# A change to a kernel

A Trainium2 kernel in Tile. Each change is traced through the code before it is run; then its result is given, and at the end why.

## The inputs

From the reference program:

~~~python
D_MODEL = 1024
BATCH = 1
SEQ = 1024
DEPTH = 1
GRID_W = 64
CTX_LEN = 256
RMS_EPS = 1e-6
SHORT_CONV = 3
D_HYENA = 512
HYENA_ORDER = 2
HYENA_EMB_BANDS = 16
HYENA_EMB_DIM = 1 + 2 * HYENA_EMB_BANDS
HYENA_FILTER_HIDDEN = 64
HYENA_DECAY_TARGET = 1e-2
HYENA_MIN_DECAY = math.log(HYENA_DECAY_TARGET) / 1.5
HYENA_MAX_DECAY = math.log(HYENA_DECAY_TARGET) / 0.3
MLSTM_HEADS = 4
MLSTM_HEAD_DIM = 128
D_MLSTM = MLSTM_HEADS * MLSTM_HEAD_DIM
MLSTM_CHUNK = 128
N_BRANCHES = 2
HY_COLS = (HYENA_ORDER + 1) * D_HYENA
ML_COLS = 4 * D_MLSTM
GATE_COLS = 4 * MLSTM_HEADS
MERGE_COLS = N_BRANCHES * D_MODEL
ML_START = HY_COLS
GATE_START = ML_START + ML_COLS
MERGE_START = GATE_START + GATE_COLS
D_IN_PROJ = MERGE_START + MERGE_COLS
N_EXPERTS = 16
EC_CAPACITY_FACTOR = 2
D_FF_EXPERT = 2 * D_MODEL
kernel_name = 'hybrid_hyena_mlstm_ecmoe_dit_layer'
~~~

The reference program's inputs, by name, type and shape:

~~~text
x: float32 [1, 1024, 1024]
c: float32 [1, 1024]
ctx: float32 [1, 256, 1024]
c_ctx: float32 [1024]
w_ada: float32 [1, 1024, 6144]
b_ada: float32 [1, 6144]
norm_mix_g: float32 [1, 1024]
norm_ffn_g: float32 [1, 1024]
w_in: float32 [1, 1024, 5648]
b_in: float32 [1, 5648]
hy_conv: float32 [1, 3, 1536]
hy_f_w1: float32 [1, 33, 64]
hy_f_b1: float32 [1, 64]
hy_f_w2: float32 [1, 64, 64]
hy_f_b2: float32 [1, 64]
hy_f_w3: float32 [1, 64, 2048]
hy_skip: float32 [1, 2, 512]
ml_conv: float32 [1, 3, 1024]
ml_norm_g: float32 [1, 512]
w_branch_hy: float32 [1, 512, 1024]
w_branch_ml: float32 [1, 512, 1024]
w_out: float32 [1, 1024, 1024]
w_router: float32 [1, 1024, 16]
w_exp1: float32 [1, 16, 1024, 2048]
w_exp3: float32 [1, 16, 1024, 2048]
w_exp2: float32 [1, 16, 2048, 1024]
final_norm_g: float32 [1024]
~~~

## The kernel

This version passes the check below. Parts that the changes do not touch are left out, as marked.

~~~python
import math
from contextlib import ExitStack
import numpy as np
import concourse.bass as bass
import concourse.tile as tile
from concourse import mybir
from concourse._compat import with_exitstack
F32 = mybir.dt.float32
F32R = mybir.dt.float32r
I32 = mybir.dt.int32
U32 = mybir.dt.uint32
BF16 = mybir.dt.bfloat16
AF = mybir.ActivationFunctionType
OP = mybir.AluOpType
AX = mybir.AxisListType
PSUM = bass.MemoryType.PSUM
DRAM = bass.MemoryType.DRAM
D = 1024
L = 1024
LC = 256
DH = 512
NE = 16
CAP = 128
DFF = 2048
EPS = 1e-6
MAGIC = 12582912.0
TWO_PI_A = 6.28125
TWO_PI_B = 2.0 * math.pi - 6.28125
QSCALE = 128.0 ** -0.5
NEG = -(2.0 ** 60)
C_ID = 0
C_MF = 128
C_MB = 256
C_DF = 384
C_DB = 394
C_SEL = 404
C_SELT = 408
C_END = 448
def constants():
    f8 = np.float64
    order = np.concatenate([np.arange(0, L, 2), np.arange(1, L, 2)])
    t = np.linspace(0.0, 1.0, L, dtype=np.float32)[:, None]
    bands = np.linspace(1e-4, 15, 16, dtype=np.float32)[None, :]
    ang = (np.float32(2.0 * math.pi / L) * np.arange(L, dtype=np.float32)[:, None]) * bands
    z = np.concatenate([t, np.cos(ang), np.sin(ang)], axis=-1).astype(np.float32)
    zT = np.ascontiguousarray(z[order].T)
    deltas = np.abs(np.linspace(math.log(1e-2) / 1.5, math.log(1e-2) / 0.3, DH, dtype=np.float32))
    dec = np.exp(-t.astype(f8) * deltas.astype(f8)[None, :]).astype(np.float32)[order]
    ms = np.concatenate([np.arange(0, 512, 2), np.arange(1, 512, 2)])
    w = np.pi * np.outer(order.astype(f8), 2 * ms.astype(f8) + 1) / 2048.0
    ftab = np.stack([np.cos(w), np.sin(w)]).astype(np.float32)
    th = np.pi * np.outer(2 * ms.astype(f8) + 1, 2 * ms.astype(f8) + 1) / 4096.0
    pq = np.stack([np.cos(th) + np.sin(th), np.cos(th) - np.sin(th)]).astype(np.float32)
    cst = np.zeros((128, C_END), np.float32)
    cst[:, C_ID:C_ID + 128] = np.eye(128)
    s_, t_ = np.meshgrid(np.arange(128), np.arange(128), indexing="ij")
    cst[:, C_MF:C_MF + 128] = np.where(s_ <= t_, 0.0, NEG)
    cst[:, C_MB:C_MB + 128] = np.where(s_ >= t_, 0.0, NEG)
    fo = list(range(10))
    bo = [1, 0] + list(range(9, 1, -1))
    for p in range(40):
        cst[p, C_DF + fo.index(p // 4)] = 1.0
        cst[p, C_DB + bo.index(p // 4)] = 1.0
        cst[p, C_SEL + p % 4] = 1.0
        cst[p % 4, C_SELT + p] = 1.0
    return {"zT": zT, "dec": dec, "ftab": ftab, "pq": pq, "cst": cst}
@with_exitstack
def layer_kernel(ctx: ExitStack, tc: tile.TileContext, A: dict, out: bass.AP, dbg=None, stop=None):
    nc = tc.nc
    V, S, T, G, SY = nc.vector, nc.scalar, nc.tensor, nc.gpsimd, nc.sync
    A = dict(A)
    cp = ctx.enter_context(tc.tile_pool(name="const", bufs=1))
    wk = ctx.enter_context(tc.tile_pool(name="wk", bufs=2))
    pp = ctx.enter_context(tc.tile_pool(name="psum", bufs=8, space=PSUM))
    dr = ctx.enter_context(tc.tile_pool(name="dram", bufs=1, space=DRAM))
    def phase(st, name, side=None):
        pool = st.enter_context(tc.tile_pool(name=name, bufs=1, reuse_waits="tile", side=side))
        def alloc(shape, dt=F32, name=None, tag=None, bufs=1):
            return pool.tile(shape, dt, name=name, tag=tag or name, bufs=bufs)
        return alloc
    def ps(name="ps"):
        return pp.tile([128, 512], F32, name=name, tag="ps")
    def w2(shape, dt=F32, name="w"):
        return wk.tile(shape, dt, name=name, tag="w2", bufs=12)
    def sm(shape, name="sm"):
        return wk.tile(shape, F32, name=name, tag="sm", bufs=16)
    def sub_lo(lo, full, hi):
        V.tensor_tensor(lo, full, hi.bitcast(F32), op=OP.subtract)
    def split(hi, lo, src):
        S.copy(hi, src)
        sub_lo(lo, src, hi)
    def mm3(o, a, b, start, stop):
        T.matmul(o, a[0], b[0], start=start, stop=False)
        T.matmul(o, a[0], b[1], start=False, stop=False)
        T.matmul(o, a[1], b[0], start=False, stop=stop)
    def dump(name, ap):
        if dbg is not None and name in dbg:
            SY.dma_start(dbg[name], ap)
    def bcast_row(ap, n):
        return bass.AP(tensor=ap.tensor, offset=ap.offset, ap=[[0, 128], [1, n]])
    def flat(name):
        a = A[name]
        n = 1
        for s in a.shape:
            n *= s
        return bass.AP(tensor=a.tensor, offset=a.offset, ap=[[1, n]])
    def rows(name, off, n):
        f = flat(name)
        return bass.AP(tensor=f.tensor, offset=f.offset + off, ap=[[128, n], [1, 128]])
    x_d, ctx_d = A["x"][0], A["ctx"][0]
    w_in = A["w_in"][0]
    w_ada = A["w_ada"][0]
    K_d = dr.tile([2, 4, 512, 512], F32, name="K_d")
    eo_d = dr.tile([2, 4, 4, 128, 2, 128], F32, name="eo_d")
    x2c_d = dr.tile([512, 1024], F32, name="x2c_d")
    o_d = dr.tile([512, 1024], F32, name="o_d")
    ga_d = dr.tile([1024, 1024], F32, name="ga_d")
    mb_d = dr.tile([1024, 1024], F32, name="mb_d")
    k_d = dr.tile([10, 128, 4, 128], F32, name="k_d")
    q_d = dr.tile([10, 128, 4, 128], F32, name="q_d")
    v_d = dr.tile([1280, 512], F32, name="v_d")
    xn_d = dr.tile([1024, 1024], F32, name="xn_d")
    acc_d = dr.tile([1024, 1024], F32, name="acc_d")
    cst = cp.tile([128, C_END], F32, name="cst")
    SY.dma_start(cst, A["cst"])
    ident = cst[:, C_ID:C_ID + 128]
    R1 = w2([128, 128], name="R1")
    SY.dma_start(R1[0:48], rows("b_ada", 0, 48))
# ... lines 129 to 139 left out
    colv = cp.tile([128, 192], F32, name="colv")
# ... lines 141 to 145 left out
    def col(i):
        return colv[:, i:i + 1]
    one_t = cp.tile([128, 1], F32, name="one_t")
    V.memset(one_t, 1.0)
    idr = cp.tile([128, 128], F32R, name="idr")
    V.tensor_copy(idr, ident)
    onesr = cp.tile([128, 128], F32R, name="onesr")
    V.memset(onesr.bitcast(F32), 1.0)
    s_pad = cp.tile([128, 8, 32], F32, name="s_pad")
# ... lines 155 to 161 left out
    ada_d = dr.tile([2, 6144], F32, name="ada_d")
    adac = cp.tile([128, 3, 4, 4, 2], F32, name="adac")
# ... lines 164 to 185 left out
    def ada_col(which, r):
        g, q0 = which // 2, 2 * (which % 2)
        return adac[:, g, q0:q0 + 2, :, r]
    filt = {}
    def sine(dst, src, b):
        a = w2([64, 512], name="sn_a")
        V.tensor_scalar(a, src, b, None, op0=OP.add)
        k = w2([64, 512], name="sn_k")
        V.tensor_scalar(k, a, 1.0 / (2.0 * math.pi), MAGIC, op0=OP.mult, op1=OP.add)
        V.tensor_scalar(k, k, -MAGIC, None, op0=OP.add)
        V.scalar_tensor_tensor(a, k, -TWO_PI_A, a, op0=OP.mult, op1=OP.add)
        V.scalar_tensor_tensor(a, k, -TWO_PI_B, a, op0=OP.mult, op1=OP.add)
        V.tensor_scalar(a, a, 3.1415925, -3.1415925, op0=OP.min, op1=OP.max)
        S.activation(dst, a, AF.Sin)
    def filter_mlp(alA, alB):
        zt = alB([33, 1024], name="zt", tag="sset", bufs=8)
        SY.dma_start(zt, A["zT"])
        w1 = w2([33, 64], name="fw1")
        SY.dma_start(w1, A["hy_f_w1"][0])
# ... lines 205 to 207 left out
        for i, n in enumerate(("hy_f_b1", "hy_f_b2")):
            f = flat(n)
            SY.dma_start(bb[:, i:i + 1], bass.AP(tensor=f.tensor, offset=f.offset, ap=[[1, 64], [1, 1]]))
        w3 = [alB([64, 2, 512], name="fw3", tag="sset", bufs=8) for _ in range(2)]
        for o in range(2):
            SY.dma_start(w3[o], A["hy_f_w3"][0][:, o * 1024:(o + 1) * 1024].rearrange("p (d c) -> p d c", d=2))
        skip = alA([128, 2, 512], name="skip")
        SY.dma_start(skip.rearrange("p a b -> p (a b)"), bcast_row(flat("hy_skip"), 1024))
        h1 = alB([64, 1024], name="fh1", tag="sset", bufs=8)
        h2 = alB([64, 1024], name="fh2", tag="sset", bufs=8)
# ... lines 218 to 228 left out
        for o in range(2):
            sd = alB([64, 2, 512], name="w3sd", tag="sset", bufs=8)
            V.tensor_tensor(sd[:, 0, :], w3[o][:, 0, :], w3[o][:, 1, :], op=OP.add)
            V.tensor_tensor(sd[:, 1, :], w3[o][:, 0, :], w3[o][:, 1, :], op=OP.subtract)
            S.copy(whh[0:64, o], sd)
            S.copy(whh[64:128, o], sd)
            sub_lo(wll[:, o], sd, whh[0:64, o])
        S.copy(hl[0:64], h2)
        V.tensor_tensor(hl[64:128], h2, hl[0:64].bitcast(F32), op=OP.subtract)
        for o in range(2):
            p = ps()
            T.matmul(p, h2[:, 0:1].to_broadcast([64, 128]), w3[o][:, 1, :], start=True, stop=True)
            V.tensor_tensor(skip[:, o, :], skip[:, o, :], p, op=OP.subtract)
        S.mul(skip, skip, 1.0 / 2048.0)
        filt.update(hl=hl, whh=whh, wll=wll, skip=skip)
    def filter_tables(kind, al):
        th = []
        for i in range(2):
            hi = al([128, 4, 512], F32R, name=f"fthi{kind}", bufs=2)
            lo = al([128, 4, 512], F32R, name=f"ftlo{kind}", bufs=2)
            for j in range(4):
                raw = w2([128, 512], name="ftraw")
                r0 = (i * 4 + j) * 128
                SY.dma_start(raw, A["ftab"][kind, r0:r0 + 128, :])
                split(hi[:, j], lo[:, j], raw)
                yield
            th.append((hi, lo))
        filt["tab", kind] = th
    def filter_taps(u, al):
        kind, o, hf = u
        sets = [[al([128, 4, 256], F32R, name="fs", tag="sset", bufs=8) for _ in range(2)] for _ in range(2)]
        filt["taps", u] = sets
        hl, whh, wll = filt["hl"], filt["whh"], filt["wll"]
        cs = slice(hf * 256, (hf + 1) * 256)
        for j2 in range(4):
            p = ps()
# ... lines 265 to 269 left out
            f = w2([128, 2, 256], name="fsf")
            js = slice((j2 % 2) * 2, (j2 % 2) * 2 + 2)
            V.tensor_tensor(f, p.rearrange("p (j c) -> p j c", j=2), filt["dec"][j2 // 2][:, js, cs], op=OP.mult)
            hi, lo = sets[j2 // 2]
            split(hi[:, js], lo[:, js], f)
            yield
    def filter_dft(u):
        kind, o, hf = u
        cs = slice(hf * 256, (hf + 1) * 256)
        sets = filt["taps", u]
        r = 1.0 / 2048.0
        for mp in range(2):
# ... lines 282 to 303 left out
            for i in range(2):
                V.scalar_tensor_tensor(res[i], pv[1], sg[i], tmp, op0=OP.mult, op1=OP.add)
                G.dma_start(K_d[o, kind * 2 + i, mp * 256:(mp + 1) * 256, cs].rearrange("(m p) c -> p m c", p=128), res[i])
    def rsqrt(ss, n, inv):
        v = sm([128, n], name="rq_v")
        V.tensor_scalar(v, ss, inv, EPS, op0=OP.mult, op1=OP.add)
        r = sm([128, n], name="rq_r")
        S.activation(r, v, AF.Sqrt)
        V.reciprocal(r, r)
        V.tensor_tensor(v, v, r, op=OP.mult)
        V.tensor_tensor(v, v, r, op=OP.mult)
        V.tensor_scalar(v, v, -0.5, 1.5, op0=OP.mult, op1=OP.add)
        V.tensor_tensor(r, r, v, op=OP.mult)
        return r
    def rms_scale(xt, junk):
        ss = sm([128, 1], name="ss")
        S.activation(junk, xt, AF.Square, accum_out=ss)
        return rsqrt(ss, 1, 1.0 / D)
    def run(*gens):
        gens = [list(g) for g in gens]
        while gens:
            for g in list(gens):
                for _ in range(g[1]):
                    try:
                        next(g[0])
                    except StopIteration:
                        gens.remove(g)
                        break
# ... lines 332 to 337 left out
    filter_mlp(alA, alB)
    filt["dec"] = [alA([128, 4, 512], name="dec", bufs=2) for _ in range(2)]
    for i in range(2):
        SY.dma_start(filt["dec"][i], A["dec"][i * 512:(i + 1) * 512].rearrange("(j p) c -> p j c", p=128))
    ag0 = ada_group(0, lambda k: alada([128, 2048], name="wada", bufs=3))
    run((filter_tables(0, alC), 1))
# ... lines 344 to 355 left out
    AB = cp.tile([128, 2, 2, 8], F32, name="AB")
# ... lines 357 to 360 left out
    al1 = phase(sx1, "hx1", side="right")
    def normed_T(src, t0, n_tiles, r, hi_of, lo_of):
        n = n_tiles * 128
        xs = []
        for i in range(n_tiles):
            xt = al1([128, 1024], name="xt", bufs=4)
            SY.dma_start(xt, src[t0 + i * 128:t0 + (i + 1) * 128, :])
            xs.append(xt)
        for xt in xs:
            rs = rms_scale(xt, w2([128, 1024], BF16, name="junk"))
            V.tensor_scalar(xt, xt, rs, None, op0=OP.mult)
            yield
        for k in range(8):
            p = ps()
            for i, xt in enumerate(xs):
                T.transpose(p[:, i * 128:(i + 1) * 128], xt[:, k * 128:(k + 1) * 128], ident)
            hi, lo = hi_of(k), lo_of(k)
            S.activation(hi, p[:, 0:n], AF.Identity, scale=AB[:, r, 0, k:k + 1], bias=AB[:, r, 1, k:k + 1])
            f = w2([128, 512], name="hxf")
            V.tensor_scalar(f[:, 0:n], p[:, 0:n], AB[:, r, 0, k:k + 1], AB[:, r, 1, k:k + 1],
# ... lines 381 to 388 left out
    def hx_gen(th):
        return normed_T(x_d, th * 512, 4, 0, lambda k: hxt[th, 0, k // 4][:, k % 4], lambda k: hxt[th, 1, k // 4][:, k % 4])
# ... lines 391 to 406 left out
    def hx(k, o, n):
        th, o = o // 512, o % 512
        return hxt[th, 0, k // 4][:, k % 4, o:o + n], hxt[th, 1, k // 4][:, k % 4, o:o + n]
    p2 = ExitStack()
    al = phase(p2, "proj")
    def w4(shape, dt=F32, name="w4"):
        return al(shape, dt, name=name, tag="w4", bufs=4)
    def load_w(segs):
        n = sum(s[1] for s in segs)
        hi, lo = [], []
        for kh in range(2):
            raw = al([128, 4, 264], name="wraw", bufs=2)
            o = 0
            for c0, m in segs:
                SY.dma_start(raw[:, :, o:o + m], w_in[kh * 512:(kh + 1) * 512, c0:c0 + m].rearrange("(k p) n -> p k n", p=128))
                o += m
            h = al([128, 4, 264], F32R, name="whi", bufs=4)
            l = al([128, 4, 264], F32R, name="wlo", bufs=4)
            split(h[:, :, 0:n], l[:, :, 0:n], raw[:, :, 0:n])
            hi.append(h)
            lo.append(l)
        return hi, lo
    def proj_fm(w, j, dst, bias, n_tok, src, start=0):
        hi, lo = w
        for t0 in range(start, start + n_tok, 512):
            n = min(512, start + n_tok - t0)
            p = ps()
            for k in range(8):
                a = hi[k // 4][:, k % 4, j * 128:(j + 1) * 128], lo[k // 4][:, k % 4, j * 128:(j + 1) * 128]
                mm3(p[:, 0:n], a, src(k, t0, n), k == 0, k == 7)
            S.activation(dst[:, t0:t0 + n], p[:, 0:n], AF.Identity, bias=bias)
    def hcs(k, o, n):
        return hc[0][:, k, o:o + n], hc[1][:, k, o:o + n]
    def conv(dst, src, w3c, n_tok, rl):
        V.tensor_scalar(dst, src, w3c[1], None, op0=OP.mult)
        dv = dst.rearrange("p (r l) -> p r l", l=rl)
        sv = src.rearrange("p (r l) -> p r l", l=rl)
        V.scalar_tensor_tensor(dv[:, :, 1:], sv[:, :, :rl - 1], w3c[0], dv[:, :, 1:], op0=OP.mult, op1=OP.add)
        V.scalar_tensor_tensor(dv[:, :, :rl - 1], sv[:, :, 1:], w3c[2], dv[:, :, :rl - 1], op0=OP.mult, op1=OP.add)
    def mcv(j):
        return [col(c_mcv + i * 8 + j) for i in range(3)]
    def hcv(j):
        return [col(c_hcv + i * 12 + j) for i in range(3)]
    def to_chunks(dst_d, c0, j, cv, n_tok):
        G.dma_start(dst_d[c0:c0 + n_tok // 128, :, j, :].rearrange("c p t -> p c t"),
                    cv[:, 0:n_tok].rearrange("p (c t) -> p c t", t=128))
# ... lines 453 to 455 left out
    vbias = w4([128, 528], name="vbias")
    f = flat("b_in")
    SY.dma_start(vbias[:, 0:512], bcast_row(bass.AP(tensor=f.tensor, offset=f.offset + 2560, ap=[[1, 512]]), 512))
    SY.dma_start(vbias[:, 512:528], bcast_row(bass.AP(tensor=f.tensor, offset=f.offset + 3584, ap=[[1, 16]]), 16))
    blocks = ([[(2560, 264)], [(2824, 248), (3584, 16)]]
              + [[(c, 256)] for c in (2048, 2304, 1536, 1792, 0, 256, 512, 768, 1024, 1280, 3072, 3328)]
              + [[(3600 + 256 * b, 256)] for b in range(8)])
    loaded = []
    def block(b):
        while len(loaded) < min(b + 2, len(blocks)):
            loaded.append(load_w(blocks[len(loaded)]))
        return loaded[b]
    def v_tiles():
# ... lines 469 to 485 left out
    def qk_tiles():
        for j in range(8):
            w = block(2 + j // 2)
            isk = j < 4
            for (n_tok, src, rl, c0) in (((256, hcs, 256, 0), (1024, hx, 64, 2)) if isk else ((1024, hx, 64, 2),)):
                pb = w4([128, 1024], name="pb")
                proj_fm(w, j % 2, pb, col(c_bin + (16 + j if isk else 8 + j)), n_tok, src)
                cv = w4([128, 1024], name="cv")
                conv(cv[:, 0:n_tok], pb[:, 0:n_tok], mcv(4 + j if isk else j - 4), n_tok, rl)
                S.activation(cv[:, 0:n_tok], cv[:, 0:n_tok], AF.Silu)
                to_chunks(k_d if isk else q_d, c0, j % 4, cv, n_tok)
            yield
    hs = [al1([128, 2, 512], name="hs", tag="xt", bufs=4) for _ in range(4)]
    def hsv(c):
        return hs[c // 2][:, c % 2, :].rearrange("p (h e) -> p h e", h=4)
    gate = {}
    def ml_gates():
# ... lines 503 to 511 left out
        for dr_ in range(2):
# ... lines 513 to 523 left out
            M = alm([40, 128], name=f"M{dr_}")
# ... lines 525 to 606 left out
    v4 = lambda t: t.rearrange("p (h e) -> p h e", h=4)
    def ml_step(dr_, c, last):
        cols, gHL, mHL, pHL = gate[dr_]
        dl = selr[:, 4 * c:4 * c + 4].unsqueeze(2).to_broadcast([104, 4, 128])
# ... lines 611 to 684 left out
    def mlstm():
        fo = list(range(10))
        bo = [1, 0] + list(range(9, 1, -1))
        for i in range(10):
            for dr_, c in ((0, fo[i]), (1, bo[i])):
                yield from ml_step(dr_, c, i == 9)
    def proj_half(w, j, t0, bias):
        hi, lo = w
        p = ps()
        for k in range(8):
            a = hi[k // 4][:, k % 4, j * 128:(j + 1) * 128], lo[k // 4][:, k % 4, j * 128:(j + 1) * 128]
            mm3(p, a, hx(k, t0, 512), k == 0, k == 7)
        t = w2([128, 512], name="sg")
        S.activation(t, p, AF.Sigmoid, bias=bias)
        return t
# ... lines 700 to 728 left out
                def post(eo=eo, part=j // 4, jc=j % 4):
                    for x_ in range(2):
                        p = ps()
                        ev = eo[:, x_].rearrange("p r i -> p (r i)")
                        for tt in range(4):
                            T.transpose(p[:, tt * 128:(tt + 1) * 128], ev[:, tt * 128:(tt + 1) * 128], ident)
                        st = w2([128, 4, 128], name="eost")
                        S.copy(st.rearrange("p a b -> p (a b)"), p)
                        G.dma_start(eo_d[part, jc, :, :, x_, :].rearrange("t p c -> p t c"), st)
# ... lines 738 to 740 left out
    def interleave(ga, gb, na, nb):
        done = 0
        for i in range(nb):
            next(gb)
            while done < na and done * nb < (i + 1) * na:
                next(ga)
                done += 1
    def ada_rest():
        for g in (1, 2):
            for _ in ada_group(g, lambda k: al1([128, 2048], name="wada", tag=("hch", "hcl")[k % 2])):
                yield
# ... lines 752 to 757 left out
    def rest_tile():
        next(rs_)
        yield
        next(rs_)
        yield
        next(rs_, None)
        next(ar, None)
        yield
    yb = {}
    def head_norm():
        hss = sm([128, 32], name="hss")
        for c in range(8):
# ... lines 770 to 772 left out
            if c % 4 == 3:
                yield
        hrs = rsqrt(hss, 32, 1.0 / 128)
        for c in range(8):
            v = hsv(c)
# ... lines 778 to 780 left out
        for n in range(2):
            for h in range(4):
# ... lines 783 to 790 left out
                else:
                    t = w4([128, 2, 512], F32R, name="yb1")
                    hi, lo = t[:, 0], t[:, 1]
                split(hi, lo, ot)
                yb[n, h] = hi, lo
                if h % 2 == 1:
                    yield
    ml = mlstm()
    for _ in range(20):
        for _ in rest_tile():
            next(ml)
    if dbg is not None and "hs" in dbg:
        for i in range(4):
            SY.dma_start(dbg["hs"][:, 2 * i:2 * i + 2], hs[i])
# ... lines 805 to 817 left out
    def load_wml(b):
        raw = al([128, 4, 264], name="wraw", bufs=2)
        SY.dma_start(raw[:, :, 0:256], A["w_branch_ml"][0][:, b * 256:(b + 1) * 256].rearrange("(k p) n -> p k n", p=128))
        hi, lo = alw([128, 4, 256], F32R, name="wmh", bufs=2), alw([128, 4, 256], F32R, name="wml", bufs=2)
        split(hi, lo, raw[:, :, 0:256])
        wml.append((hi, lo))
    def ml_branch():
        for dt_, n in ([(d_, n) for d_ in range(4) for n in range(2)]
                       + [(d_, 0) for d_ in range(4, 8)] + [(d_, 1) for d_ in range(4, 8)]):
            b, o = dt_ // 2, (dt_ % 2) * 128
            w = block(18 + b)
            while len(wml) < min(b + 2, 4):
                load_wml(len(wml))
            sg = proj_half(w, dt_ % 2, n * 512, col(c_bmg + 8 + dt_))
            p = ps()
# ... lines 833 to 837 left out
    def pair(t):
        return t.rearrange("p (x c) -> p x c", x=2)
    def hyena_data(cg):
        De = al1([128, 2, 2, 2, 128], F32R, name="De", tag="xt", bufs=4)
        Do = al1([128, 2, 2, 4, 128], F32R, name="Do", tag=("hch", "hcl")[cg % 2])
        return (De[:, 0], De[:, 1]), (Do[:, 0], Do[:, 1])
    def hyena_fill(De, Do, tt, src):
        if tt < 2:
            split(De[0][:, tt], De[1][:, tt], src)
        else:
            split(Do[0][:, tt - 2, 0:3:2], Do[1][:, tt - 2, 0:3:2], src)
            for d_ in Do:
                G.tensor_scalar(d_[:, tt - 2, 3:0:-2], d_[:, tt - 2, 0:3:2].bitcast(F32), -1.0, None, op0=OP.mult)
    hdat = {}
    def load_eo(cg):
        D_ = hyena_data(cg)
        for i in range(2):
            eo = w2([128, 2, 2, 128], name="heo")
            SY.dma_start(eo.rearrange("p t x c -> p t (x c)"), eo_d[0, cg, 2 * i:2 * i + 2].rearrange("t p x c -> p t (x c)"))
            for t in range(2):
                hyena_fill(*D_, 2 * i + t, eo[:, t])
        hdat[cg] = D_
    def load_xe(cg):
        xe = al1([128, 4, 2, 128], name="hxe", tag="xt", bufs=4)
        SY.dma_start(xe.rearrange("p t x c -> p t (x c)"), eo_d[1, cg].rearrange("t p x c -> p t (x c)"))
        hdat[cg, "x"] = xe
    pqh, pql = [], []
    def hyena_pre():
        for i in range(2):
            pqh.append(al1([128, 4, 512], F32R, name="pqh", tag="hx00", bufs=2))
            pql.append(al1([128, 4, 512], F32R, name="pql", tag="hx01", bufs=2))
        load_eo(0)
        for m in range(4):
            ms_ = slice(m * 128, (m + 1) * 128)
            for i in range(2):
                raw = w2([128, 4, 128], name="pqraw")
                SY.dma_start(raw, A["pq"][i][:, ms_].rearrange("(j p) m -> p j m", p=128))
                split(pqh[i][:, :, ms_], pql[i][:, :, ms_], raw)
            yield
            if m == 1:
# ... lines 878 to 887 left out
    if stop == "mlstm":
        sx1.close()
        return
    late = phase(ctx, "late")
    pz, p3 = ExitStack(), ExitStack()
    alz = phase(pz, "z")
    zs = [alz([128, 2, 1024], F32R, name=f"z{i}") for i in range(4)]
    al = phase(p3, "hyena")
    def tab(which, odd, row, c0, c1):
        i = which ^ odd
        return pqh[i][:, row, c0:c1], pql[i][:, row, c0:c1]
    def hyena_group(cg):
        cs = slice(cg * 128, (cg + 1) * 128)
        De, Do = hdat[cg]
        for o in range(2):
            Yh = [al([128, 6, 128], F32R, name="Yh", bufs=8) for _ in range(4)]
            Yl = [al([128, 6, 128], F32R, name="Yl", bufs=8) for _ in range(4)]
            for mt in range(4):
                Kt = w2([128, 4, 128], name="Kt")
# ... lines 907 to 922 left out
                G.tensor_tensor(t1[:, 0], t1[:, 0], t2[:, 1], op=OP.add)
                V.tensor_tensor(t1[:, 1], t1[:, 1], t2[:, 0], op=OP.subtract)
                for y in (1, 0):
                    split(Yh[mt][:, 3 * y:3 * y + 2], Yl[mt][:, 3 * y:3 * y + 2], t1[:, y, ::-1])
                S.mul(Yh[mt][:, 2::3], Yh[mt][:, 0:4:3].bitcast(F32), -1.0)
                G.tensor_scalar(Yl[mt][:, 2::3], Yl[mt][:, 0:4:3].bitcast(F32), -1.0, None, op0=OP.mult)
            if o == 1:
                x2t = al([128, 1024], name="x2t", bufs=2)
                SY.dma_start(x2t, x2c_d[cs, :])
            yield
# ... lines 933 to 955 left out
            else:
                pE, pO = ps("hyE"), ps("hyO")
                for mt in range(4):
                    odd = mt // 2
                    Y = lambda s_: (Yh[mt][:, s_], Yl[mt][:, s_])
# ... lines 961 to 968 left out
                S.copy(es, pE)
                for n, op in ((0, OP.add), (1, OP.subtract)):
                    s2 = w2([128, 2, 256], name="s2")
                    V.tensor_tensor(s2.rearrange("p r i -> p (r i)"), es, pO, op=op)
                    zt = w2([128, 512], name="zt")
                    zv, xv = (zt[:, :], x2t[:, 0:512]) if n == 0 else (zt[:, ::-1], x2t[:, 1023:511:-1])
                    V.tensor_tensor(zv.rearrange("p (i r) -> p r i", r=2), s2, xv.rearrange("p (i r) -> p r i", r=2), op=OP.mult)
                    split(zs[cg][:, 0, n * 512:(n + 1) * 512], zs[cg][:, 1, n * 512:(n + 1) * 512], zt)
            yield
    hg = [hyena_group(g) for g in range(4)]
# ... lines 979 to 987 left out
    def gate_row(row, which, q_):
        f = flat("b_ada")
        q_.dma_start(row, bcast_row(bass.AP(tensor=f.tensor, offset=f.offset + which * 1024, ap=[[1, 1024]]), 1024))
        for q in range(2):
            t = w2([128, 512], name="growt")
            c0 = which * 1024 + q * 512
            q_.dma_start(t, bcast_row(ada_d[0, c0:c0 + 512], 512))
            V.tensor_tensor(row[:, q * 512:(q + 1) * 512], row[:, q * 512:(q + 1) * 512], t, op=OP.add)
        return row
    grow2 = gate_row(late([128, 1024], name="grow2"), 2, SY)
    AB2 = late([128, 2, 8], F32, name="AB2")
    V.scalar_tensor_tensor(AB2[:, 0, :].rearrange("p (q j) -> p q j", q=2), ada_col(4, 0), 1.0,
                           colv[:, c_gff:c_gff + 8].rearrange("p (q j) -> p q j", q=2), op0=OP.add, op1=OP.mult)
    V.tensor_copy(AB2[:, 1, :].rearrange("p (q j) -> p q j", q=2), ada_col(3, 0))
    wr = w2([128, 8, 16], name="wr")
    SY.dma_start(wr, A["w_router"][0].rearrange("(k p) e -> p k e", p=128))
    wrs = late([128, 8, 16], F32, name="wrs")
    V.tensor_tensor(wrs, wr, AB2[:, 0, :].unsqueeze(2).to_broadcast([128, 8, 16]), op=OP.mult)
    rb = late([128, 16], F32, name="rb")
    p = ps()
    for k in range(8):
# ... lines 1009 to 1012 left out
    wbt = [al1([128, 2, 1024], F32R, name="wb01", tag=t) for t in ("hch", "hcl")]
    wbx = [al1([128, 1024], F32R, name="wb23", tag="xt", bufs=4) for _ in range(4)]
    wb = [(wbt[0][:, i], wbt[1][:, i]) for i in range(2)] + [(wbx[i], wbx[2 + i]) for i in range(2)]
    for ct in range(4):
        for q in range(2):
            raw = w2([128, 512], name="wbr")
            qs = slice(q * 512, (q + 1) * 512)
            SY.dma_start(raw, A["w_branch_hy"][0][ct * 128:(ct + 1) * 128, qs])
            split(wb[ct][0][:, qs], wb[ct][1][:, qs], raw)
    next(hg[2])
    next(hg[3])
    p3.close()
    if dbg is not None and "ya" in dbg:
        for ct in range(4):
            for n in range(2):
# ... lines 1028 to 1037 left out
    woA = [[al1([128, 4, 512], F32R, name="woA", tag=f"hx0{v}", bufs=2) for _ in range(2)] for v in range(2)]
    def load_wo(k, dst, c0):
        raw = w2([128, 512], name="wor")
        SY.dma_start(raw, A["w_out"][0][k * 128:(k + 1) * 128, c0:c0 + 512])
        split(dst[0], dst[1], raw)
    jobs = [(d_, n) for n in range(2) for d_ in range(8)]
    gates = []
    def gate_tiles(i):
        while len(gates) < min(i + 3, 16):
            d_, n = jobs[len(gates)]
            t = []
            for src in (ga_d, mb_d):
                a = w2([128, 512], name="gab")
                SY.dma_start(a, src[d_ * 128:(d_ + 1) * 128, n * 512:(n + 1) * 512])
                t.append(a)
            gates.append(t)
        return gates[i]
    def hy_mm(p, i, ct):
        d_, n = jobs[i]
        ds, ns = slice(d_ * 128, (d_ + 1) * 128), slice(n * 512, (n + 1) * 512)
        mm3(p, (wb[ct][0][:, ds], wb[ct][1][:, ds]), (zs[ct][:, 0, ns], zs[ct][:, 1, ns]), ct == 0, ct == 3)
    def hy_out(p, i):
        d_, n = jobs[i]
        ga, gb = gate_tiles(i)
        V.tensor_tensor(ga, p, ga, op=OP.mult)
        G.tensor_tensor(ga, ga, gb, op=OP.add)
        split(mg[n][0][:, d_], mg[n][1][:, d_], ga)
        k = i // 2
        if i % 2 == 1:
            load_wo(k, (woA[0][k // 4][:, k % 4], woA[1][k // 4][:, k % 4]), 0)
# ... lines 1068 to 1081 left out
    pxs = ExitStack()
    al = phase(pxs, "xs")
    woB = ([al1([128, 4, 512], F32R, name="woB", tag=t) for t in ("hch", "hcl")],
           [al1([128, 2, 512], F32R, name="woB", tag="xt", bufs=4) for _ in range(4)])
    def wo(v, k, m):
        if m == 0:
            return woA[v][k // 4][:, k % 4]
        return woB[0][v][:, k] if k < 4 else woB[1][2 * v + (k - 4) // 2][:, k % 2]
    xs = []
    for tt in range(8):
        xt = al([128, 1024], name="xs", bufs=8)
        SY.dma_start(xt, x_d[tt * 128:(tt + 1) * 128, :])
        xs.append(xt)
    def wo_tile(tt, m):
        n, ts_ = tt // 4, slice((tt % 4) * 128, (tt % 4 + 1) * 128)
        p = ps()
        for k in range(8):
            mm3(p, (mg[n][0][:, k, ts_], mg[n][1][:, k, ts_]), (wo(0, k, m), wo(1, k, m)), k == 0, k == 7)
        ms_ = slice(m * 512, (m + 1) * 512)
        y = w2([128, 512], name="y")
        V.tensor_tensor(y, p, grow2[:, ms_], op=OP.mult)
        (V if m else G).tensor_tensor(xs[tt][:, ms_], xs[tt][:, ms_], y, op=OP.add)
    afp = late([128, 4, 48], name="afp")
    G.memset(afp, 0.0)
    lgh = late([128, 8, 16], F32, name="lgh")
    lg = late([128, 8, 16], F32, name="lg")
    ssq = late([128, 2, 8], F32, name="ssq")
    xTs = {}
    def fin_T(tt, q):
        xq = xs[tt][:, q * 512:(q + 1) * 512]
        G.dma_start(acc_d[tt * 128:(tt + 1) * 128, q * 512:(q + 1) * 512], xq)
        S.activation(w2([128, 512], BF16, name="junk"), xq, AF.Square, accum_out=ssq[:, q, tt:tt + 1])
        p = ps()
        for k in range(4):
            T.transpose(p[:, k * 128:(k + 1) * 128], xq[:, k * 128:(k + 1) * 128], ident)
        t = w2([128, 4, 128], name="xT")
        V.tensor_copy(t, p.rearrange("p (k c) -> p k c", k=4))
        xTs[tt, q] = t
    def fin_L(tt, q):
        if q == 1:
            ss = sm([128, 1], name="ss")
            V.tensor_tensor(ss, ssq[:, 0, tt:tt + 1], ssq[:, 1, tt:tt + 1], op=OP.add)
            rs = rsqrt(ss, 1, 1.0 / D)
        pl = ps("pl")
        for k in range(4):
# ... lines 1127 to 1130 left out
        V.tensor_tensor(lg[:, tt, :], pl[:, 0:16], lgh[:, tt, :], op=OP.add)
        V.scalar_tensor_tensor(lg[:, tt, :], lg[:, tt, :], rs, rb, op0=OP.mult, op1=OP.add)
        for h in range(2):
            xn = al([128, 512], name="xn", bufs=3) if tt < 7 else w2([128, 512], name="xn")
            xq = xs[tt][:, h * 512:(h + 1) * 512]
            if tt < 7:
                S.activation(xn, xq, AF.Identity, scale=rs)
            else:
                G.tensor_scalar(xn, xq, rs, None, op0=OP.mult)
            G.dma_start(xn_d[tt * 128:(tt + 1) * 128, h * 512:(h + 1) * 512], xn)
    for q in range(2):
        for tt in range(8):
# ... lines 1143 to 1158 left out
    S.activation(sm([128, 1], name="warm"), one_t, AF.Exp)
    pxs.close()
    pmg.close()
    sx1.close()
    dump("x2", acc_d)
    if dbg is not None and "lg" in dbg:
        SY.dma_start(dbg["lg"], lg)
    if stop == "router":
        return
    mx = w2([128, 8], name="mx")
    V.tensor_reduce(mx, lg, axis=AX.X, op=OP.max)
    ex = w2([128, 8, 16], name="ex")
    V.tensor_tensor(ex, lg, mx.unsqueeze(2).to_broadcast([128, 8, 16]), op=OP.subtract)
    S.activation(ex, ex, AF.Exp)
    sx = w2([128, 8], name="sx")
    V.tensor_reduce(sx, ex, axis=AX.X, op=OP.add)
    rc = w2([128, 8], name="rc")
    V.reciprocal(rc, sx)
    for hf in range(2):
        V.tensor_tensor(afp[:, :, 32 * hf:32 * hf + 16], ex[:, 4 * hf:4 * hf + 4, :],
                        rc[:, 4 * hf:4 * hf + 4].unsqueeze(2).to_broadcast([128, 4, 16]), op=OP.mult)
    p = ps()
    for i in range(4):
        T.transpose(p[0:48, i * 128:(i + 1) * 128], afp[:, i, :], ident)
    aw = w2([48, 512], name="aw")
    vals = late([48, 128], F32, name="vals")
    idxu = late([48, 128], U32, name="idxu")
    for r in range(16):
        cur = aw if r else p[0:48, :]
        V.max(vals[:, r * 8:(r + 1) * 8], cur)
        V.max_index(idxu[:, r * 8:(r + 1) * 8], vals[:, r * 8:(r + 1) * 8], cur)
        if r < 15:
            V.match_replace(aw, vals[:, r * 8:(r + 1) * 8], cur, -1.0)
    idxf = w2([48, 128], name="idxf")
    V.tensor_copy(idxf, idxu)
    bv = w2([16, 2, 128], name="bv")
    V.tensor_copy(bv[:, 0, :], vals[32:48, ::-1])
    V.tensor_scalar(bv[:, 1, :], idxf[32:48, ::-1], 512.0, None, op0=OP.add)
    selm = w2([16, 128], name="selm")
    V.tensor_tensor(selm, vals[0:16], bv[:, 0, :], op=OP.is_ge)
    mrg = w2([16, 2, 128], name="mrg")
    V.tensor_tensor(mrg[:, 0, :], vals[0:16], bv[:, 0, :], op=OP.max)
    dfi = w2([16, 128], name="dfi")
    V.tensor_tensor(dfi, idxf[0:16], bv[:, 1, :], op=OP.subtract)
    V.tensor_tensor(dfi, dfi, selm, op=OP.mult)
    V.tensor_tensor(mrg[:, 1, :], dfi, bv[:, 1, :], op=OP.add)
    p = ps()
    for i in range(2):
        T.transpose(p[:, i * 16:(i + 1) * 16], mrg[:, i, :], ident[0:16, 0:16])
    gatec = late([128, 16], F32, name="gatec")
    V.tensor_copy(gatec, p[:, 0:16])
    idxc = late([128, 16], I32, name="idxc")
    V.tensor_copy(idxc, p[:, 16:32])
    dump("gatec", gatec)
    dump("idxc", idxc)
    if stop == "topk":
        return
    p5 = ExitStack()
    al = phase(p5, "moe", side="right")
    w1d, w3d, w2d = A["w_exp1"][0], A["w_exp3"][0], A["w_exp2"][0]
    RAW, PAIR = 14, 5
    ring = {}
    def slot(name, i, n, shape, dt=F32):
        t = ring.pop((name, i), None)
        return al(shape, dt, name=name, tag=f"{name}{i % n}") if t is None else t
    def raw_tile(i):
        return slot("er", i, RAW, [128, 4, 512])
    def pair_tiles(i):
        return slot("eh", i, PAIR, [128, 2, 512], F32R), slot("el", i, PAIR, [128, 2, 512], F32R)
    def place(t, *key):
        ring[key] = t
    def place_raw(*ii):
        for i in ii:
            place(raw_tile(i), "er", i)
    def place_pair(*ii):
        for i in ii:
            for t, v in zip(pair_tiles(i), ("eh", "el")):
                place(t, v, i)
    place(al([128, 1024], name="xg"), "xg")
    place(al([128, 8, 128], F32R, name="xgh"), "xgh")
    place(al([128, 8, 128], F32R, name="xgl"), "xgl")
    place(al([128, 1024], name="ye"), "ye")
    place_raw(*range(6, 9))
    place_pair(0, 1, 2, 3)
    place_pair(*range(4, PAIR))
    place_raw(*range(9, RAW))
    place_raw(4, 5)
    place_raw(0, 1, 2, 3)
    def one(name, shape, dt=F32):
        t = ring.pop((name,), None)
        return al(shape, dt, name=name) if t is None else t
    steps = [(e, fq) for e in range(NE) for fq in range(4)]
    slabs = []
    for i in range(len(steps) + 1):
        if i < len(steps):
            e, fq = steps[i]
            fs = slice(fq * 512, (fq + 1) * 512)
            for wd in (w1d, w3d):
                for kh in range(2):
                    slabs.append(wd[e, kh * 512:(kh + 1) * 512, fs])
        if i > 0:
            e, fq = steps[i - 1]
            for n in range(2):
                slabs.append(w2d[e, fq * 512:(fq + 1) * 512, n * 512:(n + 1) * 512])
    raws, pairs = [], []
    taken = [0]
    def fill(n):
        while True:
            while len(raws) < min(len(pairs) // 2 + RAW, len(slabs)):
                raw = raw_tile(len(raws))
                SY.dma_start(raw, slabs[len(raws)].rearrange("(k p) n -> p k n", p=128))
                raws.append(raw)
            i = len(pairs)
            if i >= min(n + PAIR, 2 * len(slabs)):
                return
            hi, lo = pair_tiles(i)
            raw = raws[i // 2][:, 2 * (i % 2):2 * (i % 2) + 2]
            S.copy(hi, raw)
            (G if i < 6 or i % 6 == 5 else V).tensor_tensor(lo, raw, hi.bitcast(F32), op=OP.subtract)
            pairs.append((hi, lo))
    def take():
        n = taken[0]
        taken[0] += 1
        fill(n)
        return pairs[n]
    def gather(e):
        xg = one("xg", [128, 1024])
        G.indirect_dma_start(out=xg, out_offset=None, in_=xn_d,
                             in_offset=bass.IndirectOffsetOnAxis(ap=idxc[:, e:e + 1], axis=0))
        return xg
    def gather_T(xg):
        gh, gl = one("xgh", [128, 8, 128], F32R), one("xgl", [128, 8, 128], F32R)
        for n in range(2):
            p = ps()
            for k in range(4):
                T.transpose(p[:, k * 128:(k + 1) * 128], xg[:, (n * 4 + k) * 128:(n * 4 + k + 1) * 128], ident)
            f = w2([128, 4, 128], name="xgf")
            ks = slice(n * 4, n * 4 + 4)
            V.tensor_tensor(f, p.rearrange("p (k c) -> p k c", k=4),
                            AB2[:, 0, ks].unsqueeze(2).to_broadcast([128, 4, 128]), op=OP.mult)
            V.tensor_tensor(f, f, AB2[:, 1, ks].unsqueeze(2).to_broadcast([128, 4, 128]), op=OP.add)
            split(gh[:, ks], gl[:, ks], f)
        return gh, gl
    def up(x):
        p = ps("pup")
        for kh in range(4):
            hi, lo = take()
            for k in range(2):
                kk = kh * 2 + k
                mm3(p, (x[0][:, kk], x[1][:, kk]), (hi[:, k], lo[:, k]), kk == 0, kk == 7)
        return p
    def act_T(g):
        p = ps()
        for k in range(4):
            T.transpose(p[:, k * 128:(k + 1) * 128], g[:, k * 128:(k + 1) * 128], ident)
        hi, lo = w2([128, 4, 128], F32R, name="gh"), w2([128, 4, 128], F32R, name="gl")
        split(hi, lo, p.rearrange("p (k c) -> p k c", k=4))
        return hi, lo
    def down(fq, gt, acc):
        for n in range(2):
            for kh in range(2):
                wh, wl = take()
                for j in range(2):
                    k = kh * 2 + j
                    mm3(acc[n], (gt[0][:, k], gt[1][:, k]), (wh[:, j], wl[:, j]), fq == 0 and k == 0, fq == 3 and k == 3)
    def finish(e, acc):
        ye = one("ye", [128, 1024])
        for n in range(2):
            ns = slice(n * 512, (n + 1) * 512)
            V.scalar_tensor_tensor(ye[:, ns], acc[n], gatec[:, e:e + 1], grow5[:, ns], op0=OP.mult, op1=OP.mult)
        G.indirect_dma_start(out=acc_d, out_offset=bass.IndirectOffsetOnAxis(ap=idxc[:, e:e + 1], axis=0),
                             in_=ye, in_offset=None, compute_op=OP.add)
    fill(0)
    xg = gather(0)
    xs = {0: gather_T(xg)}
    grow5 = gate_row(late([128, 1024], name="grow5", tag="grow2"), 5, G)
    g_prev = None
    acc = None
    for i in range(len(steps) + 1):
        if i < len(steps):
            e, fq = steps[i]
            if fq == 1 and e + 1 < NE:
                xg = gather(e + 1)
            pa = up(xs[e])
        if g_prev is not None:
            gt = act_T(g_prev)
        if i < len(steps):
            pb = up(xs[e])
            if fq == 3 and e + 1 < NE:
                xs[e + 1] = gather_T(xg)
        if g_prev is not None:
            pe_, pf = steps[i - 1]
            if pf == 0:
                acc = [ps("acc0"), ps("acc1")]
            down(pf, gt, acc)
            if pf == 3:
                finish(pe_, acc)
        if i < len(steps):
            s = w2([128, 512], name="sil")
            S.activation(s, pa, AF.Silu)
            g_prev = w2([128, 512], name="gg")
            V.tensor_tensor(g_prev, s, pb, op=OP.mult)
    gfin = late([128, 1024], name="gfin", tag="grow2")
    SY.dma_start(gfin, bcast_row(flat("final_norm_g"), 1024))
    for tt in range(8):
        xt = al([128, 1024], name="xf", tag=f"er{tt % RAW}")
        SY.dma_start(xt, acc_d[tt * 128:(tt + 1) * 128, :])
        rs = rms_scale(xt, al([128, 1024], name="junk", tag=f"eh{tt % 3}"))
        V.scalar_tensor_tensor(xt, xt, rs, gfin, op0=OP.mult, op1=OP.mult)
        SY.dma_start(out[0, tt * 128:(tt + 1) * 128, :], xt)
    p5.close()
_INS = ["x", "c", "ctx", "c_ctx", "w_ada", "b_ada", "norm_mix_g", "norm_ffn_g", "w_in", "b_in", "hy_conv",
        "hy_f_w1", "hy_f_b1", "hy_f_w2", "hy_f_b2", "hy_f_w3", "hy_skip", "ml_conv", "ml_norm_g", "w_branch_hy",
        "w_branch_ml", "w_out", "w_router", "w_exp1", "w_exp3", "w_exp2", "final_norm_g"]
def kernel(**inputs):
    import concourse.bacc as _bacc
    from concourse.bass_utils import run_bass_kernel_spmd as _run
    nc = _bacc.Bacc("TRN2", target_bir_lowering=False, num_devices=1)
    arrays, aps = {}, {}
    given = {n: np.ascontiguousarray(inputs[n]) for n in _INS}
    given.update(constants())
    for name, a in given.items():
        arrays[f"in_{name}_dram"] = a
        aps[name] = nc.dram_tensor(f"in_{name}_dram", a.shape, mybir.dt.from_np(a.dtype), kind="ExternalInput").ap()
    out = nc.dram_tensor("out_0_dram", (1, L, D), F32, kind="ExternalOutput").ap()
    with tile.TileContext(nc) as tc:
        layer_kernel(tc, aps, out)
    r = _run(nc, [arrays], core_ids=[0])
    return r.results[0]["out_0_dram"]
~~~

## The check

Each version is built for the chip and then run in the instruction-level simulator with its race detector on. The run must end, and the outputs must be finite and agree with the reference within bounds. A version can fail by a data race, a semaphore race, a deadlock, NaN or inf, wrong values, a read of memory that it has not written, or a refusal by the build. The simulator fills memory that was never written with NaN and refuses most reads of bytes that still belong to an earlier tile. Tile gives a tile its slot at its first write; tiles of one tag take their slots in the order in which the code first writes them, while other ready work may be reordered; a deadlock over slots is found when the kernel is built.

## Change 1, to the kernel above

~~~diff
--- before.py
+++ after.py
@@ -63,7 +63,8 @@
         cst[p, C_DB + bo.index(p // 4)] = 1.0
         cst[p, C_SEL + p % 4] = 1.0
         cst[p % 4, C_SELT + p] = 1.0
-    return {"zT": zT, "dec": dec, "ftab": ftab, "pq": pq, "cst": cst}
+    tok = np.arange(L, dtype=np.float32)
+    return {"tok": tok, "zT": zT, "dec": dec, "ftab": ftab, "pq": pq, "cst": cst}
 @with_exitstack
 def layer_kernel(ctx: ExitStack, tc: tile.TileContext, A: dict, out: bass.AP, dbg=None, stop=None):
     nc = tc.nc
@@ -1209,6 +1210,8 @@
     V.tensor_copy(gatec, p[:, 0:16])
     idxc = late([128, 16], I32, name="idxc")
     V.tensor_copy(idxc, p[:, 16:32])
+    idxl = late([128, 1], F32, name="idxl")
+    V.tensor_copy(idxl, p[:, 31:32])
     dump("gatec", gatec)
     dump("idxc", idxc)
     if stop == "topk":
@@ -1274,7 +1277,7 @@
             hi, lo = pair_tiles(i)
             raw = raws[i // 2][:, 2 * (i % 2):2 * (i % 2) + 2]
             S.copy(hi, raw)
-            (G if i < 6 or i % 6 == 5 else V).tensor_tensor(lo, raw, hi.bitcast(F32), op=OP.subtract)
+            (G if i < 6 or (i % 6 == 5 and i < 2 * len(slabs) - 12) else V).tensor_tensor(lo, raw, hi.bitcast(F32), op=OP.subtract)
             pairs.append((hi, lo))
     def take():
         n = taken[0]
@@ -1321,11 +1324,12 @@
                 for j in range(2):
                     k = kh * 2 + j
                     mm3(acc[n], (gt[0][:, k], gt[1][:, k]), (wh[:, j], wl[:, j]), fq == 0 and k == 0, fq == 3 and k == 3)
+    def scaled(e, acc, n, dst):
+        V.scalar_tensor_tensor(dst, acc[n], gatec[:, e:e + 1], grow5[:, n * 512:(n + 1) * 512], op0=OP.mult, op1=OP.mult)
     def finish(e, acc):
         ye = one("ye", [128, 1024])
         for n in range(2):
-            ns = slice(n * 512, (n + 1) * 512)
-            V.scalar_tensor_tensor(ye[:, ns], acc[n], gatec[:, e:e + 1], grow5[:, ns], op0=OP.mult, op1=OP.mult)
+            scaled(e, acc, n, ye[:, n * 512:(n + 1) * 512])
         G.indirect_dma_start(out=acc_d, out_offset=bass.IndirectOffsetOnAxis(ap=idxc[:, e:e + 1], axis=0),
                              in_=ye, in_offset=None, compute_op=OP.add)
     fill(0)
@@ -1351,21 +1355,56 @@
             if pf == 0:
                 acc = [ps("acc0"), ps("acc1")]
             down(pf, gt, acc)
-            if pf == 3:
+            if pf == 3 and pe_ < NE - 1:
                 finish(pe_, acc)
         if i < len(steps):
             s = w2([128, 512], name="sil")
             S.activation(s, pa, AF.Silu)
             g_prev = w2([128, 512], name="gg")
             V.tensor_tensor(g_prev, s, pb, op=OP.mult)
-    gfin = late([128, 1024], name="gfin", tag="grow2")
-    SY.dma_start(gfin, bcast_row(flat("final_norm_g"), 1024))
+    n_raw = [len(raws)]
+    def spare(shape, dt=F32, name=None):
+        n_raw[0] += 1
+        return al(shape, dt, name=name, tag=f"er{(n_raw[0] - 1) % RAW}")
+    tg = spare([128, 2, 1024], name="tg")
+    SY.dma_start(tg[:, 0], bcast_row(A["tok"], 1024))
+    xf = []
+    for i in range(4):
+        t = spare([128, 2, 1024], name="xf")
+        for j in range(2):
+            tt = 2 * i + j
+            SY.dma_start(t[:, j], acc_d[tt * 128:(tt + 1) * 128, :])
+            xf.append(t[:, j])
+        if i == 0:
+            SY.dma_start(tg[:, 1], bcast_row(flat("final_norm_g"), 1024))
+    hot = spare([128, 1024], F32R, name="hot")
+    G.tensor_scalar(hot, tg[:, 0], idxl, None, op0=OP.is_equal)
+    yhl = spare([128, 2, 2, 512], F32R, name="yhl")
+    for n in range(2):
+        t = w2([128, 512], name="yel")
+        scaled(NE - 1, acc, n, t)
+        split(yhl[:, 0, n], yhl[:, 1, n], t)
+    sq = spare([128, 8, 2], name="sq")
+    def last(t0):
+        rs = rsqrt(sq[:, t0:t0 + 2, 0], 2, 1.0 / D)
+        for i in range(2):
+            xt = xf[t0 + i]
+            if i == 0:
+                V.scalar_tensor_tensor(xt, xt, rs[:, i:i + 1], tg[:, 1], op0=OP.mult, op1=OP.mult)
+            else:
+                S.activation(xt, xt, AF.Identity, scale=rs[:, i:i + 1])
+                G.tensor_tensor(xt, xt, tg[:, 1], op=OP.mult)
+            SY.dma_start(out[0, (t0 + i) * 128:(t0 + i + 1) * 128, :], xt)
     for tt in range(8):
-        xt = al([128, 1024], name="xf", tag=f"er{tt % RAW}")
-        SY.dma_start(xt, acc_d[tt * 128:(tt + 1) * 128, :])
-        rs = rms_scale(xt, al([128, 1024], name="junk", tag=f"eh{tt % 3}"))
-        V.scalar_tensor_tensor(xt, xt, rs, gfin, op0=OP.mult, op1=OP.mult)
-        SY.dma_start(out[0, tt * 128:(tt + 1) * 128, :], xt)
+        for n in range(2):
+            p = ps()
+            for v in range(2):
+                T.matmul(p, hot[:, tt * 128:(tt + 1) * 128], yhl[:, v, n], start=(v == 0), stop=(v == 1))
+            V.tensor_tensor(xf[tt][:, n * 512:(n + 1) * 512], p, xf[tt][:, n * 512:(n + 1) * 512], op=OP.add)
+        S.activation(spare([128, 1024], name="junk"), xf[tt], AF.Square, accum_out=sq[:, tt, 0:1])
+        if tt % 2 == 1 and tt > 1:
+            last(tt - 3)
+    last(6)
     p5.close()
 _INS = ["x", "c", "ctx", "c_ctx", "w_ada", "b_ada", "norm_mix_g", "norm_ffn_g", "w_in", "b_in", "hy_conv",
         "hy_f_w1", "hy_f_b1", "hy_f_w2", "hy_f_b2", "hy_f_w3", "hy_skip", "ml_conv", "ml_norm_g", "w_branch_hy",
~~~

### Trace

1. Hunks in order.
 - `constants`: adds the input `tok`, 1024 fp32 values 0..1023, shape (1024,).
 - Top-k end: `idxl`, late pool, [128,1] F32, copied from PSUM `p[:, 31:32]`.
 - `fill`: the low-part subtract of the last 12 pairs moves from `G` to `V`.
 - `finish` is split into `scaled` and the scatter, which writes the same `ye` halves.
 - Main loop: expert 15 no longer calls `finish`; its two `acc` banks stay live past the loop.
 - Tail: `spare` takes tiles from tags `er0`..`er13` (one slot each). `tg`, four `xf`, `hot`, `yhl`, `sq` and eight `junk` use it. Matmuls of `hot` by `yhl` replace the last scatter. `gfin` and the `eh` junk tiles go.

2. `tok`. `kernel` turns each entry of `constants()` into a dram tensor, so `A["tok"]` exists. `bcast_row(A["tok"], 1024)` reads offset 0, `[[0,128],[1,1024]]`, which is within 1024 elements. It fills `tg[:, 0]`. Closed.

3. `idxl`. Transpose i=1 writes `p[:, 16:32]`; column 31 is the index of expert 15, the same source as `idxc[:, 15]`. The source values are integers below 1024 held in fp32, so `is_equal` against `tok` is exact. VectorE reads PSUM fp32 into SBUF, which is legal. The late growth is one tiny tile.

4. `fill` rule. There are 768 pairs. Indices from 756 with i % 6 == 5 are 761 and 767, and both now run on `V`. The operands are SBUF tiles starting at partition 0, the kind that `V` already handles for other i. The result is the same subtraction.

5. `acc` of expert 15. Its allocation comes at i=61 (pf==0), and `down` at i=64 ends with stop at k==3. Is anything else waiting for these banks? The `ps` tag has 8 slots. After i=64 no `ps()` call comes before the two `scaled(NE - 1, acc, n, t)` calls, which read both banks and release them. The tail's `ps()` calls then have enough slots. Closed by those calls.

6. Values of the correction. `hot[p, token]` is 1 where the token equals row p's index. `T.matmul(p, hot[:, tt*128:...], yhl[:, v, n])` gives [128 tokens, 512] = the sum over slots of hi plus lo. This is the scatter-add by another route. v=0 starts and v=1 stops, in one bank. `hot` is F32R written by GpSimd from SBUF operands only. `split` writes both parts of `yhl` before the matmul. `V.tensor_tensor(xf.., p, xf.., add)` has one PSUM input. All legal.

7. DRAM order. The `xf` loads read the tile `acc_d`, which the scatters of experts 0..14 write. Both are named accesses of one DRAM tile, so a dependency is tracked and the loads wait on those semaphores. The missing expert 15 scatter is replaced by step 6.

8. Starting value of `n_raw`. Slabs: trips 0..63 add 4 each (256), trips 1..64 add 2 each (128), total 384. `fill` for the last takes loads all of them, so `len(raws)` is 384. 384 mod 14 = 384 − 378 = 6.

9. Tags by hand, in order of `spare`:
 - `tg`: index 384, `er6`
 - `xf` 0..3: 385..388, `er7`, `er8`, `er9`, `er10`
 - `hot`: 389, `er11`
 - `yhl`: 390, `er12`
 - `sq`: 391, `er13`
 - `junk` tt=0..5: 392..397, `er0`..`er5`
 - `junk` tt=6: 398, 398 mod 14 = 6, `er6`
 - `junk` tt=7: 399, `er7`
 That is sixteen tiles over fourteen tags, so whatever the start, tile 15 falls on the tag of `tg` and tile 16 on that of the first `xf`.
 Sizes: `tg`, `xf` and `yhl` are each 2048 × 4 = 8192 bytes, equal to a raw tile [128,4,512]; `hot` and `junk` are 4096. No slot grows.

10. First turn of the tags. `er6` was last held by raw 370, `er0` by raw 378. Their readers are the `S.copy(hi, raw)` and the subtracts of `fill`, all earlier and none dependent on the tail. `tg` and `junk` 0..5 therefore get slots.

11. `er7` at tt=7. Is the first `xf` tile (tokens of tt 0 and 1) dead by then? `last(t0)` is called at tt=3 with 0, tt=5 with 2, tt=7 with 4, then `last(6)` after the loop. `last(0)` does the final accesses of `xf[0]` and `xf[1]`, ending with the output DMAs. Of `sq` it needs only `sq[:, 0:2, 0]`, written at tt=0 and 1. So `er7` frees without needing tt=7. Closed.

12. `er6` at tt=6. Is `tg` dead by then? Reads of `tg[:, 0]` end with `hot`. But `tg[:, 1]` holds the final norm gain, read in every `last`: `V.scalar_tensor_tensor(xt, xt, rs[:, i:i + 1], tg[:, 1], ...)` and `G.tensor_tensor(xt, xt, tg[:, 1], ...)`. At tt=6 the calls `last(4)` and `last(6)` are still to come. A tile's release depends on all its accessors, so `tg` frees `er6` only after `last(6)` has read it.

13. Dependence of `last(6)`. It starts with `rsqrt(sq[:, 6:8, 0], 2, 1.0 / D)`. `sq[:, 6, 0]` is written by `S.activation(spare([128, 1024], name="junk"), xf[6], AF.Square, accum_out=sq[:, 6, 0:1])`. That instruction is also the first write of the tt=6 `junk`, and so needs the `er6` slot.
 Chain: tt=6 activation waits for release of `tg` → release waits for the `tg[:, 1]` reads in `last(6)` → those wait for `rs` → `rs` waits for `sq[:, 6, 0]` → the tt=6 activation.

14. Could a second slot or a reordering break the chain? `spare` calls `al(shape, dt, name=name, tag=...)`, and `alloc` has `bufs=1`, so `er6` has one slot. Every link is a data or slot dependency, so moving other ready work does not help. The earlier version put `junk` on `eh{tt % 3}` and the gain on `grow2`, outside this ring; those placements are removed. The cycle stands on every schedule.

15. Remaining places. In `sq` only element 0 of the last dim is written and only it is read. The `rsqrt` tiles are [128,2] from `sm`. Nothing here fails earlier.

16. Weighing. Values, operands, PSUM slots and DRAM order close. The one fault is certain: the fifteenth `spare` tile wants the slot of `tg`, whose last readers need the result of that tile's first writer. Forecast: the scheduler finds a slot deadlock at build.

Verdict before the run: it deadlocks (chance of passing: 4 in 100).

### Result

The version deadlocked.

~~~text
DeadlockException: Deadlock detected!
Tile junk_21105 (needed by I-21106, InstActivation from kernel.py::1404) is waiting for a slot of tag 'er6' of pool 'moe' (bufs=1); all of that tag's slots are held by tg_20982.
If the tiles on a line above must be live at the same time, raise bufs= for their tag or give some of them another tag.
  line 1423, in kernel: with tile.TileContext(nc) as tc:
~~~

## Trying a fix

Steps 9 and 12 to 14 found this fault: the message's `junk_21105` is the tt=6 `junk`, and `tg_20982`, the holder of `er6` (bufs=1), is `tg`. A repair must supply `junk` slots that nothing read by `last(6)` holds; `eh0`..`eh2` have the size.

~~~diff
--- before.py
+++ after.py
@@ -1402,5 +1402,5 @@
                 T.matmul(p, hot[:, tt * 128:(tt + 1) * 128], yhl[:, v, n], start=(v == 0), stop=(v == 1))
             V.tensor_tensor(xf[tt][:, n * 512:(n + 1) * 512], p, xf[tt][:, n * 512:(n + 1) * 512], op=OP.add)
-        S.activation(spare([128, 1024], name="junk"), xf[tt], AF.Square, accum_out=sq[:, tt, 0:1])
+        S.activation(al([128, 1024], name="junk", tag=f"eh{tt % 3}"), xf[tt], AF.Square, accum_out=sq[:, tt, 0:1])
         if tt % 2 == 1 and tt > 1:
             last(tt - 3)
~~~

With `junk` gone from `spare`, eight tiles remain, indices 384 to 391 on `er6`..`er13`, so the ring does not wrap. The tags `eh0`..`eh2` last held pairs 765 to 767, whose readers are expert 15's `down` matmuls, ahead of the tail; each later `junk` waits only for an earlier activation. Both shapes take 4096 bytes, so no slot grows. The remaining risk is a build refusal or race in the new tail that the deadlock hid. Chance of passing: 90 in 100.

The patched version passed the check.

The pass confirms that the slot cycle is gone and that the check finds no second fault behind it; the patched version was not run on a chip. The patch cures the fault. It keeps the whole change and gives up only the placement of `junk` in the raw ring: each `junk` shares `eh0` to `eh2` with the last pairs and with the `junk` three turns before. The gain could instead have kept a tile outside the ring, as `gfin` had on `grow2`; that was not run.

## Why change 1 failed

The rule comes from the release rule that step 12 uses and from `alloc`, whose default is one buffer to a tag: a tile may reuse such a tag only if no remaining use of the tag's holder, read or write, depends on the new tile's first writer. Before the change the gain lay in `gfin` on `grow2` and `junk` on the `eh` tags, so no `junk` waited for a reader of the gain.

On a chip. The build stops while the instructions are being ordered, so no program exists and nothing reaches a chip.

The trace in hindsight. Steps 12 and 13 decided it: the gain is still needed by `last(6)`, which needs the sum that the tt=6 activation produces. The message bears out the start value 6 of step 8, and step 9's count of sixteen tiles over fourteen tags holds. One clause is false and harmless: step 1 says that the subtract of the last 12 pairs moves from `G` to `V`, but only pairs 761 and 767 move, as step 4 counts; the other ten were on `V` already. Step 11's claim that `er7` frees in time stays not run, because the build stopped at `er6` and in the patched version no `junk` takes an `er` tag; the code supports it, since `last(0)` is the last user of the first `xf` tile and needs no sums but those of tt 0 and 1.

To carry over. When scratch tiles are moved onto a rotating set of one-buffer tags, count all the tiles taken. For each tile whose tag already has a holder, an older tile or, where the count passes the number of tags, one of the new ones, check that no remaining use of the holder depends on the new tile's first writer.
